# A change to a kernel

A Trainium2 kernel in Tile. Each change is traced through the code before it is run; then its result is given, and at the end why.

## The inputs

From the reference program:

~~~python
D_MODEL = 1024
BATCH = 1
SEQ = 1024
DEPTH = 1
GRID_W = 64
CTX_LEN = 256
D_HYENA = 512
HYENA_ORDER = 2
FILTER_EMB = 33
FILTER_WIDTH = 64
FILTER_TARGET = 1e-2
FAST_DECAY_PCT = 0.3
SLOW_DECAY_PCT = 1.5
N_HEADS = 4
HEAD_DIM = 64
D_ATTN = N_HEADS * 2 * HEAD_DIM
ROPE_BASE = 10000.0
Q_BLOCK = 128
D_FF = ((8 * D_MODEL + 3 * 256 - 1) // (3 * 256)) * 256
EPS = 1e-6
OFF_Q = (HYENA_ORDER + 1) * D_HYENA
OFF_K = OFF_Q + D_ATTN
OFF_V = OFF_K + D_ATTN
OFF_G = OFF_V + D_ATTN
N_COLS = OFF_G + 2 * D_MODEL
kernel_name = 'hybrid_hyena_diffattn_dit_block'
~~~

The reference program's inputs, by name, type and shape:

~~~text
x: float32 [1, 1024, 1024]
c: float32 [1, 1024]
ctx: float32 [1, 256, 1024]
c_ctx: float32 [1024]
w_ada: float32 [1, 1024, 6144]
b_ada: float32 [1, 6144]
g_mix_pre: float32 [1, 1024]
g_mix_post: float32 [1, 1024]
g_ffn_pre: float32 [1, 1024]
g_ffn_post: float32 [1, 1024]
w_in: float32 [1, 1024, 5120]
hy_conv_w: float32 [1, 3, 1536]
hy_conv_b: float32 [1, 1536]
hy_f_w1: float32 [1, 33, 64]
hy_f_b1: float32 [1, 64]
hy_f_w2: float32 [1, 64, 64]
hy_f_b2: float32 [1, 64]
hy_f_w3: float32 [1, 64, 2048]
hy_f_b3: float32 [1, 2048]
hy_f_freq: float32 [1, 64]
hy_bias: float32 [1, 2, 512]
lambda_q1: float32 [1, 64]
lambda_k1: float32 [1, 64]
lambda_q2: float32 [1, 64]
lambda_k2: float32 [1, 64]
att_subln_g: float32 [1, 128]
w_hy_up: float32 [1, 512, 1024]
w_att_up: float32 [1, 512, 1024]
w_out: float32 [1, 1024, 1024]
w_ffn_gate: float32 [1, 1024, 2816]
w_ffn_up: float32 [1, 1024, 2816]
w_ffn_down: float32 [1, 2816, 1024]
~~~

## The kernel

This version passes the check below. Parts that the changes do not touch are left out, as marked.

~~~python
import math
import numpy as np
import concourse.bass as bass
import concourse.tile as tile
from concourse import mybir
from concourse.masks import make_identity
F32 = mybir.dt.float32
F32R = mybir.dt.float32r
I32 = mybir.dt.int32
AF = mybir.ActivationFunctionType
ALU = mybir.AluOpType
AX = mybir.AxisListType
PSUM = bass.MemoryType.PSUM
DRAM = bass.MemoryType.DRAM
P = 128
L, D, C, DFF = 1024, 1024, 256, 2816
KD = D // P
NMIN = 40
NF = DFF // P
# ... lines 20 to 22 left out
NQUAD, NPAIR, NGEN = 4, 4, 8
# ... lines 24 to 27 left out
NHK, NUT = 3, 2
NKB = 3
NS, NTR = 3, 2
NHY = 6
FILL3 = ((10, 0), (1, 11), (2, 12), (3, 4, 5))
NGT = 16
NAB = 2
NGB = 12
UPO = (0, 0, 1, 1)
AP1 = 0
FCUT = (1, 0, 0, 0)
FCUT3 = (2, 2, 2, 0)
S0 = (0, 1, 4, 5)
S2 = (14, 16, 18, 20, 22)
S1 = (2, 4, 11, 13)
NHS = 12
NC11 = 3
LA = 1
DR = 1
SQB = 3
EPS = 1e-6
SQ = math.sqrt(0.5)
MAGIC = 12582912.0
RSQ0 = float(0x5F375A00)
PI2_A = 6.28125
PI2_B = float(np.float32(2 * math.pi - 6.28125))
LAM_INIT = 0.8 - 0.6
V_BADA, V_GMPRE, V_GMPOST, V_GFPRE, V_GFPOST = 0, 48, 56, 64, 72
V_CW, V_CB, V_DB, V_SUB = 80, 116, 128, 136
NV = 137
def block_kernel(tc, xT, ctxT, cvec, cT, wada1, wada, vecs, lamv, dbias, zT, fw1, fw2, fv, fw3, decay, mfs, mis, rope,
                 win, wup, wout, wgate, wupf, wdown, outT):
    nc = tc.nc
    V, A, G, T = nc.vector, nc.scalar, nc.gpsimd, nc.tensor
    HSE = V
    LO = [V]
    FE = ((V, V, G, V) * 2, (G, V, G, V, V, G, V, V))
    CE = ((V,), (V,), (V,), (V,), (V,))
    SE = (V,)
    QE = (V,)
    DAE = V
    DE = {p: (V,) for p in range(1, 8)}
    AE = (V,)
    M2ENG = V
    RENG, RLENG = V, G
    def tt(out, a, b, op, eng=None):
        (eng or V).tensor_tensor(out=out, in0=a, in1=b, op=op)
    def stt(out, a, s, b, op0, op1):
        V.scalar_tensor_tensor(out=out, in0=a, scalar=s, in1=b, op0=op0, op1=op1)
    def ts(out, a, s1, s2, op0, op1, eng=None):
        (eng or V).tensor_scalar(out=out, in0=a, scalar1=s1, scalar2=s2, op0=op0, op1=op1)
    def act(out, in_, func, bias=0.0, scale=1.0, **k):
        A.activation(out=out, in_=in_, func=func, bias=bias, scale=scale, **k)
    def f(ap):
        return ap.bitcast(F32)
    def rawdma(out, in_, eng=None):
        (eng or nc.sync).dma_start(out=f(out) if out.dtype == F32R else out,
                                   in_=f(in_) if in_.dtype == F32R else in_)
    import contextlib
    root = contextlib.ExitStack()
    def pool(name, bufs=1, side=None, **k):
        return tc.tile_pool(name=name, bufs=bufs, side=side, **k)
    cp = root.enter_context(pool("consts", side="left"))
    dp = root.enter_context(pool("scratch", space=DRAM))
    wp = root.enter_context(pool("wring", side="left"))
    ident = cp.tile([P, P], F32, name="ident")
    make_identity(nc, ident)
    ones = cp.tile([P, P], F32, name="ones")
    G.memset(ones, 1.0)
    vec = cp.tile([P, NV], F32, name="vec")
    nc.sync.dma_start(out=vec, in_=vecs)
    cols = cp.tile([P, 64], F32, name="cols")
    lamc = cp.tile([P, 4], F32, name="lamc")
    mcol = cp.tile([P, 48], F32, name="mcol")
    def wload_raw(src, nk=8):
        raw = wp.tile([P, nk * P], F32, tag="wraw", bufs=2, name="wraw")
        nc.sync.dma_start(out=raw if len(src.shape) == 2 else raw.rearrange("p (h q) -> p h q", h=2), in_=src)
        return raw
    def wload(src, nk=8, neng=None):
        return wsplit(wload_raw(src, nk), nk, neng)
    def wsplit(raw, nk=8, neng=None):
        hi = wp.tile([P, nk * P], F32R, tag="whi", bufs=2, name="whi")
        lo = wp.tile([P, nk * P], F32R, tag="wlo", bufs=2, name="wlo")
        A.copy(out=hi, in_=raw)
        tt(lo, raw, f(hi), ALU.subtract, neng or LO[0])
        return hi, lo
    def proj(ps, whi, wlo, xs, start=True, stop=True):
        n = len(xs)
        seq = [(whi, 0, k) for k in range(n)] + [(wlo, 0, k) for k in range(n)] + [(whi, 1, k) for k in range(n)]
        for i, (w, j, k) in enumerate(seq):
            T.matmul(out=ps, lhsT=w[:, k * P:(k + 1) * P], rhs=xs[k][j],
                     start=start and i == 0, stop=stop and i == len(seq) - 1)
    def silu_bc(dst, eng=None):
        (eng or nc.sync).dma_start(out=dst, in_=cvec.broadcast_to([P, D]))
        act(dst, dst, AF.Silu)
    def ada_tile(dstcol, sbc, j, tag_pool, nb=NWA):
        w = tag_pool.tile([P, D], F32, tag="wada", bufs=nb, name="wada_t")
        nc.sync.dma_start(out=w, in_=wada[j - 16])
        V.tensor_tensor_reduce(out=w, in0=w, in1=sbc, scale=1.0, scalar=vec[:, V_BADA + j:V_BADA + j + 1],
                               op0=ALU.mult, op1=ALU.add, accum_out=dstcol)
    def rsqrt_tail(r, m, q):
        ri = r.bitcast(I32)
        ts(ri, m.bitcast(I32), 1, None, ALU.logical_shift_right, ALU.bypass)
        ts(ri, ri, -1.0, RSQ0, ALU.mult, ALU.add)
        for _ in range(3):
            tt(q, r, m, ALU.mult)
            stt(q, q, -0.5, r, ALU.mult, ALU.mult)
            stt(r, q, 1.5, r, ALU.add, ALU.mult)
    def rstd_dg(pt, acc, n, dim, sp, tag, bufs, dtag="dg"):
        nb = n // P
        ss = pt.tile([P, 512], F32, tag=tag, bufs=bufs, name="ss")
        for b in range(nb):
            T.matmul(out=ss[:, b:b + 1], lhsT=acc[:, b * P:(b + 1) * P], rhs=ones[:, 0:1], start=True, stop=True)
        r = sp.tile([P, 4], F32, tag="rs", bufs=2, name="rs")
        m = sp.tile([P, 4], F32, tag="rs_m", bufs=2, name="rs_m")
        q = sp.tile([P, 4], F32, tag="rs_q", bufs=2, name="rs_q")
        ts(m[:, :nb], ss[:, :nb], 1.0 / dim, EPS, ALU.mult, ALU.add)
        rsqrt_tail(r[:, :nb], m[:, :nb], q[:, :nb])
        dg = sp.tile([P, n], F32, tag=dtag, bufs=1, name="dg")
        for b in range(nb):
            ts(dg[:, b * P:(b + 1) * P], ident, r[:, b:b + 1], None, ALU.mult, ALU.bypass)
        return dg
    def diag_bc(pt, dg, n, tag, bufs):
        bc = pt.tile([P, 512], F32, tag=tag, bufs=bufs, name="bc")
        T.matmul(out=bc[:, :n], lhsT=ones, rhs=dg, start=True, stop=True)
        return bc
    def rstd_bc(pt, acc, n, dim, sp, tag, bufs):
        return diag_bc(pt, rstd_dg(pt, acc, n, dim, sp, tag, bufs), n, tag, bufs)
    hstack = contextlib.ExitStack()
    hp = hstack.enter_context(pool("h", side="left"))
    h_hi = [None] * KD
    h_lo = [None] * KD
    kspec = [[dp.tile([P, 8, 512], F32, name=f"kspec{o}{c}") for c in range(2)] for o in range(2)]
    praw = [dp.tile([P, L], F32, name=f"praw{i}") for i in range(12)]
    graw = [dp.tile([P, L], F32, name=f"graw{i}") for i in range(16)]
    zs = [[dp.tile([P, L], F32R, name=f"zs{j}{i}") for i in range(4)] for j in range(2)]
    qs = [[dp.tile([P, L], F32R, name=f"qs{j}{i}") for i in range(4)] for j in range(2)]
    ks = [[dp.tile([P, L + C], F32R, name=f"ks{j}{i}") for i in range(4)] for j in range(2)]
    vs = [[dp.tile([P, 10, P], F32R, name=f"vs{j}{i}") for i in range(4)] for j in range(2)]
    ys = [dp.tile([P, L], F32, name=f"ys{i}") for i in range(4)]
    yn = [[dp.tile([P, L], F32R, name=f"yn{j}{i}") for i in range(3)] for j in range(2)]
    gstk = contextlib.ExitStack()
    gpl = gstk.enter_context(pool("gt", side="left"))
    pacc = gstk.enter_context(pool("pacc", bufs=2, side="right", space=PSUM))
    fstack = contextlib.ExitStack()
    fp = fstack.enter_context(pool("fft", side="right"))
    pf = fstack.enter_context(pool("pf", bufs=6, side="left", space=PSUM))
# ... lines 175 to 180 left out
    RE, IM = slice(0, 256), slice(256, 512)
    SLOT = {0: 0, 2: 1, 1: 2, 3: 3}
    def pm_i(out, a, b, sign):
        minus, plus = (ALU.subtract, ALU.add) if sign > 0 else (ALU.add, ALU.subtract)
# ... lines 185 to 188 left out
    def dft8_even(S, sign, out):
        t02, t13 = pair(), pair()
        tt(t02, S[:, 0::2], S[:, 1::2], ALU.add)
        tt(t13, S[:, 0::2], S[:, 1::2], ALU.subtract)
        tt(out[:, 0], t02[:, 0], t02[:, 1], ALU.add)
        tt(out[:, 1], t02[:, 0], t02[:, 1], ALU.subtract)
        pm_i(out[:, 2:4], t13[:, 0], t13[:, 1], sign)
    def dft8_odd(D, sign, out, d3neg=False):
        ab, U, Q = pair(), pair(), pair()
        tt(ab[:, 0], D[:, 2], D[:, 3], ALU.add if d3neg else ALU.subtract)
        tt(ab[:, 1], D[:, 2], D[:, 3], ALU.subtract if d3neg else ALU.add)
        pm_i(U, D[:, 0], D[:, 1], sign)
        pm_i(Q, ab[:, 0], ab[:, 1], sign)
        fl_ = lambda t: t.rearrange("p a b -> p (a b)")
        stt(fl_(out[:, 0:2]), fl_(Q), SQ, fl_(U), ALU.mult, ALU.add)
        stt(fl_(out[:, 2:4]), fl_(Q), -SQ, fl_(U), ALU.mult, ALU.add)
    def sd_from_psum(p0, p1, S, D, slot):
        xb = fp.tile([P, 512], F32, tag="xb", bufs=2, name="xb")
        A.copy(out=xb, in_=p1)
        tt(S[:, slot], p0, xb, ALU.add)
        tt(D[:, slot], p0, xb, ALU.subtract)
    def gscale(dst, gcol, sccol):
        ts(dst, sccol, 1.0, gcol, ALU.add, ALU.mult)
    fstk = contextlib.ExitStack()
    fl = fstk.enter_context(pool("filt", side="right"))
# ... lines 214 to 233 left out
        ap2 = [pacc.tile([P, 512], F32, tag="acc", name="ada_ps") for z in range(2)]
# ... lines 235 to 257 left out
    def sin_arg(ps, bcol):
        ys_ = fp.tile([P, 4, 512], F32, tag="quad", bufs=NQUAD, name="sy")
        y, kk = ys_[:, 0], ys_[:, 1]
# ... lines 261 to 267 left out
    ps = psf()
    for n in range(2):
        T.matmul(out=ps[n * 64:(n + 1) * 64, :], lhsT=w1, rhs=zt[:, n * 512:(n + 1) * 512], start=True, stop=True)
    act(hd1, sin_arg(ps, fvt[:, 0:1]), AF.Sin)
    ps = psf()
    for n in range(2):
        hs = slice(n * 64, (n + 1) * 64)
        T.matmul(out=ps[hs, :], lhsT=w2[hs, :], rhs=hd1[hs, :], start=True, stop=True)
# ... lines 276 to 278 left out
    A.copy(out=hd_hi, in_=hdf)
    tt(hd_lo, hdf, f(hd_hi), ALU.subtract)
    xk = []
    def load_x(ks):
        for k in ks:
            xk.append(hp.tile([P, L], F32, tag="hx", bufs=8, name="xk"))
            nc.sync.dma_start(out=xk[k], in_=xT[k])
    def matrices(dst, src, tile):
        d5 = dst.rearrange("p (j r) q m -> p j r (q m)", j=2)
        for r in (0, 2, 1, 3):
            raw = tile()
# ... lines 290 to 293 left out
        matrices(mf, mfs, lambda: wp.tile([P, 1024], F32, tag="wraw", bufs=2, name="mraw"))
# ... lines 295 to 298 left out
    def filter_spec(o, c):
# ... lines 300 to 305 left out
        A.copy(out=fh, in_=fr)
# ... lines 307 to 310 left out
        def make(r):
# ... lines 312 to 314 left out
            cs = slice(r * P, (r + 1) * P)
# ... lines 316 to 332 left out
        def sd(r, S, D):
            p0 = spec(r)
            p1 = spec(r + 4)
# ... lines 336 to 341 left out
    def x_stats():
        acc = fp.tile([P, L], F32, tag="quad", bufs=NQUAD, name="acc")
        act(acc, xk[0], AF.Square)
        for k in range(1, KD):
            sq = fp.tile([P, L], F32, tag="pair", bufs=NPAIR, name="sq")
# ... lines 347 to 354 left out
        for n in range(2):
            dg = gpl.tile([P, 512], F32, tag="gt", bufs=2, name="dg")
            for b in range(4):
                ts(dg[:, b * P:(b + 1) * P], ident, rq[:, 8 + n * 4 + b:9 + n * 4 + b], None, ALU.mult, ALU.bypass)
            bc = psf("bc")
            T.matmul(out=bc, lhsT=ones, rhs=dg, start=True, stop=True)
            bcs.append(bc)
    def x_scale(k):
        for n in range(2):
            sl = slice(n * 512, (n + 1) * 512)
# ... lines 365 to 369 left out
        A.copy(out=h_hi[k], in_=x)
# ... lines 371 to 404 left out
    def raw_tile(m, dst, ps_tile=None, gt_tile=None):
        whi, wlo = wload(win[m])
        for n in range(2):
            ps = ps_tile() if ps_tile else pacc.tile([P, 512], F32, tag="acc", name="ps")
# ... lines 409 to 412 left out
    start = dict(
        A=lambda: ada_ps.update({0: ada_rows(0)}), B=lambda: ada_ps.update({1: ada_rows(1)}),
# ... lines 415 to 417 left out
        G=lambda: [modulate(k) for k in range(4)], H=lambda: [modulate(k) for k in range(4, KD)],
# ... lines 419 to 428 left out
    def hyena_conv(m, dst):
        raw = yp.tile([P, L + 2], F32, tag="cv", bufs=1, name="cv")
# ... lines 431 to 435 left out
        act(dst, v(1), AF.Identity, bias=vec[:, V_CB + m:V_CB + m + 1], scale=w[1])
# ... lines 437 to 440 left out
    def fftconv(u, o, c, p, filler):
        by_r = lambda t: t.rearrange("p h (a r) -> p h r a", r=8)
        S, D_ = quad(), quad()
        for r in (0, 2, 1, 3):
            pt = psf()
# ... lines 446 to 460 left out
        def times_k(X, half):
            for b in range(2):
                kk = yp.tile([P, 2, 512], F32, tag="hk", bufs=NHK, name="kk")
# ... lines 464 to 499 left out
        H = quad()
# ... lines 501 to 504 left out
        H = quad()
# ... lines 506 to 509 left out
    def hyena_out(c, z):
        for h in range(2):
            hi = yp.tile([P, L], F32R, tag="hk", bufs=NHK, name="zhi")
            lo = yp.tile([P, L], F32R, tag="hk", bufs=NHK, name="zlo")
# ... lines 514 to 522 left out
    def raws(*ms):
        for m in ms:
            raw_tile(m, praw[m])
    tiles = [(m, praw[m]) for m in (2, 3, 6, 7, 8, 9, 10, 11)] + [(24 + j, graw[j]) for j in range(NGT)]
# ... lines 527 to 545 left out
    at = contextlib.ExitStack()
# ... lines 547 to 550 left out
    def pacc_tile(name="ps"):
        if pc:
            return pc[0].tile([P, 512], F32, tag="acc", name=name)
# ... lines 554 to 557 left out
        V.tensor_tensor_reduce(out=lamt[:, i * 128:i * 128 + 64], in0=lamt[:, i * 128:i * 128 + 64],
                               in1=lamt[:, i * 128 + 64:i * 128 + 128], scale=1.0, scalar=0.0,
                               op0=ALU.mult, op1=ALU.add, accum_out=lamc[:, i:i + 1])
# ... lines 561 to 568 left out
    def v_out(hd, vT, t0, nt):
        pt = pa.tile([P, 512], F32, tag="tr", bufs=NTR, name="pt")
# ... lines 571 to 574 left out
        A.copy(out=vh[:, :nt * P], in_=pt[:, :nt * P])
# ... lines 576 to 579 left out
        ps = pacc_tile()
# ... lines 581 to 583 left out
        A.copy(out=kh[:, :C], in_=ps[:, :C])
# ... lines 585 to 588 left out
        ps = pacc_tile()
        proj(ps[:, :C], whi, wlo, chx)
        vT = ap.tile([P, 512], F32, tag="raw", bufs=3, name="vT")
        A.copy(out=vT[:, :C], in_=ps[:, :C])
        v_out(hd, vT, 8, 2)
    def qk_tile(m, dst, ctx=None):
        whi, wlo = wload(win[m])
        for n in range(2):
            sl = slice(n * 512, (n + 1) * 512)
            ps = pacc_tile()
            proj(ps, whi, wlo, hx[n])
            sw = ap.tile([P, 512], F32, tag="raw", bufs=3, name="sw")
# ... lines 601 to 605 left out
            hi = ap.tile([P, 512], F32R, tag="hl", bufs=6, name="qhi")
            lo = ap.tile([P, 512], F32R, tag="hl", bufs=6, name="qlo")
# ... lines 608 to 613 left out
    def v_tile(hd, ctx=None):
        whi, wlo = wload(win[20 + hd])
# ... lines 616 to 618 left out
            vT = ap.tile([P, 512], F32, tag="raw", bufs=3, name="vT")
# ... lines 620 to 637 left out
    bc = rstd_bc(pa, csq[:, 0], C, D, xp, "tr", NTR)
# ... lines 639 to 643 left out
        A.copy(out=c_hi[:, k], in_=cx[:, k])
# ... lines 645 to 660 left out
    def load_head(hd):
        KS = []
        for i in range(2):
            KS.append(a2.tile([P, L + C], F32R, tag="KS", bufs=NKB, name="KS"))
            for j in range(2):
                rawdma(KS[i][j * 64:(j + 1) * 64], ks[j][hd][i * 64:(i + 1) * 64])
        VH = a2.tile([P, 10, P], F32R, tag="VH", bufs=NKB, name="VH")
        VL = a2.tile([P, 10, P], F32R, tag="VH", bufs=NKB, name="VL")
        rawdma(VH, vs[0][hd])
        rawdma(VL, vs[1][hd])
        return KS, VH, VL
    def attn_group(hd, hl, qg, mid):
        KS, VH, VL = hl
        Q = []
        for j in range(2):
            q = a2.tile([P, 2, 256], F32R, tag="Q", bufs=4, name="Q")
            src = qs[j][hd][:, qg * 256:(qg + 1) * 256].rearrange("(i d) t -> d i t", i=2)
            for z in range(2):
                rawdma(q[z * 64:(z + 1) * 64], src)
            Q.append(q)
        av = []
        for qt in range(2):
            st_ = a2.tile([P, 12], F32, tag="st", bufs=4, name="st_")
            pp = []
            for i in range(2):
                pr = a2.tile([P, L + C], F32, tag="P", bufs=NP, name="pr")
                prev = None
                for c, (c0, cn) in enumerate(((0, 512), (512, 512), (1024, 256))):
                    S = psS.tile([P, 512], F32, tag="S", bufs=NS, name="S")
                    for j in range(2):
                        T.matmul(out=S[:, :cn], lhsT=Q[j][:, i, qt * P:(qt + 1) * P],
                                 rhs=KS[i][:, c0:c0 + cn], start=j == 0, stop=j == 1)
                    mc = st_[:, 6 + 3 * i + c:7 + 3 * i + c]
                    V.tensor_scalar(out=pr[:, c0:c0 + cn], in0=S[:, :cn], scalar1=-0.125, scalar2=prev,
                                    op0=ALU.mult, op1=ALU.min, accum_out=mc)
                    prev = mc
                act(pr, pr, AF.Exp, bias=prev, scale=-1.0, accum_out=st_[:, 2 + i:3 + i])
                pp.append(pr)
            V.reciprocal(out=st_[:, 4:6], in_=st_[:, 2:4])
            tt(st_[:, 5:6], st_[:, 5:6], neglam, ALU.mult)
            act(pp[1], pp[1], AF.Copy, scale=st_[:, 5:6])
            stt(pp[0], pp[0], st_[:, 4:5], pp[1], ALU.mult, ALU.add)
            av.append(pp[0])
# ... lines 704 to 706 left out
        for kp in range(5):
            pt = pa.tile([P, 512], F32, tag="tr", bufs=NTR, name="pt")
            for b in range(2):
                for qt in range(2):
                    kt = 2 * kp + b
                    T.transpose(out=pt[:, b * 256 + qt * P:b * 256 + (qt + 1) * P],
                                in_=av[qt][:, kt * P:(kt + 1) * P], identity=ident)
            ah = a2.tile([P, 512], F32R, tag="ah", bufs=2, name="ah")
            al = a2.tile([P, 512], F32R, tag="al", bufs=3, name="al")
            A.copy(out=ah, in_=pt)
            tt(al, pt, f(ah), ALU.subtract)
            for b in range(2):
                kt = 2 * kp + b
                xs = slice(b * 256, (b + 1) * 256)
                T.matmul(out=pv[:, :256], lhsT=VH[:, kt], rhs=ah[:, xs], start=kt == 0, stop=False)
                T.matmul(out=pv[:, :256], lhsT=VL[:, kt], rhs=ah[:, xs], start=False, stop=False)
                T.matmul(out=pv[:, :256], lhsT=VH[:, kt], rhs=al[:, xs], start=False, stop=kt == 9)
        ov = a2.tile([P, 256], F32, tag="ov", bufs=2, name="ov")
        A.copy(out=ov, in_=pv[:, :256])
        nc.sync.dma_start(out=ys[hd][:, qg * 256:(qg + 1) * 256], in_=ov)
        sq = a2.tile([P, 256], F32, tag="osq", bufs=1, name="osq")
        act(sq, pv[:, :256], AF.Square)
        for qt in range(2):
            T.matmul(out=pv[:, 256 + qt:257 + qt], lhsT=sq[:, qt * P:(qt + 1) * P], rhs=ones[:, 0:1],
                     start=True, stop=True)
        c0 = hd * 8 + qg * 2
        V.tensor_copy(out=ssall[:, c0:c0 + 2], in_=pv[:, 256:258])
    ms_ = contextlib.ExitStack()
    left = {}
    def open_mix():
        hstack.close()
        zp = ms_.enter_context(pool("zmix", side="left"))
# ... lines 739 to 741 left out
        zq = left["zs"].enter_context(pool("zq", side="left"))
        left["z"] = [[zq.tile([P, L], F32R, name=f"z{j}{i}") for i in range(4)] for j in range(2)]
        for j in range(2):
            for i in range(4):
                rawdma(left["z"][j][i], zs[j][i])
    def up_tile(m, b, src, acc_pool):
        whi, wlo = wload(wup[m][:, b * 512:(b + 1) * 512], 4)
        mix = left["mix"][m]
        for n in range(2):
            sl = slice(n * 512, (n + 1) * 512)
            g = []
            for j in range(2 * b):
                g.append(left["gp"].tile([P, 512], F32, tag="g", bufs=NGB, name="g"))
                nc.sync.dma_start(out=g[j], in_=graw[j * 8 + m][:, sl])
            ps = acc_pool()
            proj(ps, whi, wlo, [(src[0][k][:, sl], src[1][k][:, sl]) for k in range(4)])
            yield n, sl, g, ps, mix
    def hy_up(m, acc_pool):
        for n, sl, g, ps, mix in up_tile(m, 0, left["z"], acc_pool):
            A.copy(out=mix[:, sl], in_=ps)
    def y_rstd(hd, pool_):
        cs = slice(hd * 8, hd * 8 + 8)
        w = pool_.tile([P, 24], F32, tag="yrs", bufs=2, name="yrs")
        ts(w[:, 0:8], ssall[:, cs], 1.0 / P, EPS, ALU.mult, ALU.add)
        rsqrt_tail(w[:, 8:16], w[:, 0:8], w[:, 16:24])
        ts(rs[:, cs], w[:, 8:16], 1.0 - LAM_INIT, None, ALU.mult, ALU.bypass)
    def y_scale(hd, n, yr, dg, bcp):
        for b in range(4):
            c0 = hd * 8 + n * 4 + b
            ts(dg[:, b * P:(b + 1) * P], ident, rs[:, c0:c0 + 1], None, ALU.mult, ALU.bypass)
        T.matmul(out=bcp, lhsT=ones, rhs=dg, start=True, stop=True)
        stt(yr, yr, vec[:, V_SUB:V_SUB + 1], bcp, ALU.mult, ALU.mult)
    def y_norm(hd):
        y_rstd(hd, a2)
        for n in range(2):
            sl = slice(n * 512, (n + 1) * 512)
            yr = ap.tile([P, 512], F32, tag="raw", bufs=3, name="yr")
            nc.sync.dma_start(out=yr, in_=ys[hd][:, sl])
            dg = ap.tile([P, 512], F32, tag="t1", bufs=2, name="dg")
            y_scale(hd, n, yr, dg, pacc_tile())
            hi = ap.tile([P, 512], F32R, tag="hl", bufs=6, name="yhi")
            lo = ap.tile([P, 512], F32R, tag="hl", bufs=6, name="ylo")
            A.copy(out=hi, in_=yr)
            tt(lo, yr, f(hi), ALU.subtract)
            rawdma(yn[0][hd][:, sl], hi)
            rawdma(yn[1][hd][:, sl], lo)
    rs = cp.tile([P, 32], F32, name="rs32")
# ... lines 789 to 791 left out
    for j in range(NGT, 16):
        gt_tile = lambda: ap.tile([P, 512], F32, tag="raw", bufs=3, name="gt")
        fill[(j - NGT) % 3].append(lambda j=j: raw_tile(24 + j, graw[j], pacc_tile, gt_tile))
    LO[0] = G
# ... lines 796 to 803 left out
            parts = [[(lambda q=q: hy_up(q, pacc_tile)) if q < 8 else (lambda q=q: y_norm(q - 10)) for q in qs_]
                     for qs_ in FILL3]
        for qg in range(4):
            fs = parts[qg]
            cut = FCUT3[qg] if hd == NH - 1 else FCUT[qg]
            attn_group(hd, hl, qg, fs[:cut])
            for fn in fs[cut:]:
                fn()
    y_rstd(NH - 1, cp)
    at.close()
    LO[0] = V
    mx = contextlib.ExitStack()
# ... lines 816 to 822 stand in the diff
    yr = mp.tile([P, L], F32, name="yr")
    nc.sync.dma_start(out=yr, in_=ys[NH - 1])
    for hd in range(NH - 1):
        for j in range(2):
            rawdma(yt_[j][hd], yn[j][hd])
    for n in range(2):
        dg = mp.tile([P, 512], F32, tag="dg", bufs=2, name="dg")
        sl = slice(n * 512, (n + 1) * 512)
        y_scale(NH - 1, n, yr[:, sl], dg, pacc2("bcp"))
    A.copy(out=yt_[0][NH - 1], in_=yr)
    tt(yt_[1][NH - 1], yr, f(yt_[0][NH - 1]), ALU.subtract)
    for m in range(NHY, 8):
        hy_up(m, pacc2)
# ... lines 836 to 838 left out
    left["gp"] = yst.enter_context(pool("gates", side="right"))
    def att_up(m):
        for n, sl, g, ps, mix in up_tile(m, 1, yt_, pacc2):
            act(g[0], g[0], AF.Sigmoid)
            act(g[1], g[1], AF.Sigmoid)
            tt(mix[:, sl], mix[:, sl], g[0], ALU.mult)
            tt(g[1], g[1], ps, ALU.mult)
            tt(mix[:, sl], mix[:, sl], g[1], ALU.add)
            A.copy(out=mixh[m][:, sl], in_=mix[:, sl])
            tt(mixl[m][:, sl], mix[:, sl], f(mixh[m][:, sl]), ALU.subtract)
            yield
    for m in range(0, 8, 2):
        ups = [att_up(m), att_up(m + 1)]
        for i in UPO if m == 6 else (0, 0, 1, 1):
            next(ups[i])
# ... lines 854 to 860 stand in the diff
    sc3 = mp.tile([P, D], F32, name="sc3")
    silu_bc(sc3)
    jobs = list(range(16 + NA1, 48))
    def xc(name):
        return rt.tile([P, 512], F32, tag="xc", bufs=16, name=name)
    def split_tile(pool_, tag, bufs):
        return [pool_.tile([P, 512], F32R, tag=tag, bufs=bufs, name=tag) for _ in range(2)]
    def sq_acc(accq, src, first, sp_, tag="sqt", eng=V):
        if first:
            act(accq, src, AF.Square)
        else:
            s = sp_.tile([P, 512], F32, tag=tag, bufs=SQB if tag == "sqt" else 1, name="sqt")
            act(s, src, AF.Square)
            tt(accq, accq, s, ALU.add, eng)
    def post_norm(bc, outs, gcol, x_in, after):
        for k in range(KD):
# ... lines 877 to 884 stand in the diff
        A.copy(out=pair_[0], in_=src)
        tt(pair_[1], src, f(pair_[0]), ALU.subtract, eng)
    om_of = [None, None]
    accq_of = [None, None]
# ... lines 889 to 905 stand in the diff
            if n == 0:
                X0[k] = split_tile(rt, "hfa", 16)
                act(X0[k][0], xh[n][k], AF.Identity, bias=sh)
                stt(X0[k][1], xh[n][k], sh, f(X0[k][0]), ALU.add, ALU.subtract)
            else:
                act(xh[n][k], xh[n][k], AF.Identity, bias=sh)
        yield
    for n in range(2):
        sl = slice(n * 512, (n + 1) * 512)
        accq_of[n] = accq = mp.tile([P, 512], F32, tag="accq", bufs=2, name="accq")
        for k in range(KD):
            nc.sync.dma_start(out=xh[n][k], in_=xT[k][:, sl])
        late = []
        om_of[n] = om = []
        for m in range(8):
            whi, wlo = wload(wout[m])
            ps = bank()
            proj(ps, whi, wlo, [(mixh[k][:, sl], mixl[k][:, sl]) for k in range(8)])
            sq_acc(accq, ps, m == 0, mp)
            late.append(ps)
            if n == 1 and m in S0:
                next(mid)
            if n == 0 or m >= S0[3]:
                for q in late:
                    o = mp.tile([P, 512], F32, tag="om", bufs=8, name="om")
                    A.copy(out=o, in_=q)
                    om.append(o)
                late = []
            for j in jobs[:NA2 if n == 0 else 1]:
                ada_tile(cols[:, j:j + 1], sc3, j, mp, NWB)
            jobs = jobs[NA2 if n == 0 else 1:]
        if n == 0:
            mid = between(0)
            tt(mcol[:, 16:24], vec[:, V_GMPOST:V_GMPOST + 8], cols[:, 16:24], ALU.mult)
            stt(mcol[:, 24:32], cols[:, 32:40], 1.0, vec[:, V_GFPRE:V_GFPRE + 8], ALU.add, ALU.mult)
        else:
            tt(mcol[:, 32:40], vec[:, V_GFPOST:V_GFPOST + 8], cols[:, 40:48], ALU.mult)
    mx.close()
    ff = contextlib.ExitStack()
    gp = ff.enter_context(pool("ffn", side="right"))
    NH2 = NF // 2
    class Sets:
        n = 0
        def add(self, src, eng=None):
            c = slice(self.n % 2 * 512, self.n % 2 * 512 + 512)
            if self.n % 2 == 0:
                self.t = [wp.tile([P, 1024], F32R, tag=t, bufs=2, name=t) for t in ("whi", "wlo")]
            self.n += 1
            hi, lo = self.t[0][:, c], self.t[1][:, c]
            A.copy(out=hi, in_=src)
            tt(lo, src, f(hi), ALU.subtract, eng or V)
            return hi, lo
    sets = Sets()
    def product(ps, w, xs):
        seq = [(0, 0, k) for k in range(4)] + [(0, 1, k) for k in range(4)] + [(1, 0, k) for k in range(4)]
        for i, (a, b, k) in enumerate(seq):
            T.matmul(out=ps, lhsT=w[a][:, k * P:(k + 1) * P], rhs=xs[k][b],
                     start=i == 0, stop=i == 11)
# ... lines 964 to 979 stand in the diff
    def fin11(j, b):
# ... lines 981 to 994 stand in the diff
            pr = split_tile(pool_, tag, bufs)
            split_to(pr, src[k], engs[k % len(engs)])
            out.append(pr)
        return out
    def combine(dst, a, b):
        for k in range(4):
            tt(dst[k], a[k], b[k], ALU.subtract)
    XT = {1: X0[0:4], 2: X0[4:8]}
    fcp = []
    def combos():
        B11, B21, B12, B22 = xh[0][0:4], xh[0][4:8], xh[1][0:4], xh[1][4:8]
        for k in range(4):
            act(B11[k], B11[k], AF.Identity, bias=cols[:, 24 + k:25 + k])
        combine(B11, B12, B11)
        XT[5] = operand(gp, "hfb", 16, B11, CE[0])
        yield
        combine(B12, B22, B12)
        XT[7] = operand(gp, "hfb", 16, B12, CE[1])
        yield
        XT[3] = operand(fc, "hfc", 24, B22, CE[2])
        yield
        combine(B22, B22, B11)
        XT[6] = operand(fc, "hfc", 24, B22, CE[3])
        yield
        for k in range(4):
            act(B21[k], B21[k], AF.Identity, bias=cols[:, 28 + k:29 + k])
        combine(B21, B21, B22)
# ... lines 1022 to 1036 stand in the diff
        tt(A21, A11, A21, ALU.subtract)
# ... lines 1038 to 1051 stand in the diff
            wset[g] = sets.add(src[j][p], SE[p % len(SE)] if g >= nhead else HSE)
# ... lines 1053 to 1088 stand in the diff
    for g in range(LA):
        need(g)
    for g, (j, p) in enumerate(flat):
        if g in S1:
            next(mid)
            if g == S1[3]:
                ws_.close()
                fc = ff.enter_context(pool("ffc", side="left"))
                RA, RB, RC = (rt, "hfa", 16), (gp, "hfb", 16), (fc, "hfc", 24)
                mix = combos()
        if g in S2:
            next(mix)
        if g < nhead and p == 2 and j + 2 < NHS:
            src[j + 2] = prep(j + 2, True)
        if g == nhead - LA:
            src[0] = prep(0)
        if g >= nhead and p == 7 and j + 1 < NJ:
# ... lines 1106 to 1112 stand in the diff
            keep[p] = xc("kp") if j < NHS else gp.tile([P, 512], F32, tag="p1", bufs=NHS, name="kp")
            A.copy(out=keep[p], in_=b)
        elif p == 2:
            fin11(j, b)
        elif p == 3:
            b3 = b
        elif p == 6:
            u2 = p1.pop(j)
            tt(u2, u2, b, ALU.add)
            tt(keep[5], keep[5], u2, ALU.add)
            tt(u2, u2, keep[7], ALU.add)
            tt(keep[7], keep[7], keep[5], ALU.add)
            out_block(j, 3, keep[7])
            tt(keep[5], keep[5], b3, ALU.add)
            out_block(j, 1, keep[5])
# ... lines 1128 to 1185 stand in the diff
    root.close()
def f32r(v):
    b = v.astype(np.float32).view(np.uint32)
    return ((b + 0x7FF + ((b >> 12) & 1)) & np.uint32(0xFFFFF000)).view(np.float32)
def _constants():
    t = np.linspace(0.0, 1.0, L, dtype=np.float32)
    w = (np.float32(2.0 * math.pi / L) * np.arange(L, dtype=np.float32))[:, None]
    fr = np.linspace(1e-4, 15, 16, dtype=np.float32)[None, :]
    z = np.concatenate([t[:, None], np.cos(fr * w), -np.sin(fr * w)], axis=-1).astype(np.float32)
    perm = (8 * np.arange(128)[None, :] + np.arange(8)[:, None]).reshape(-1)
    zT = np.ascontiguousarray(z[perm].T)
    deltas = np.abs(np.linspace(math.log(1e-2) / 1.5, math.log(1e-2) / 0.3, 512, dtype=np.float32))
# ... lines 1198 to 1202 left out
    for r in range(8):
        th = 2 * np.pi * np.outer(8 * a + r, a + 0.5) / 2048
        mf[r, :, 0], mf[r, :, 1] = np.cos(th), -np.sin(th)
        mi[r, :, 0], mi[r, :, 1] = np.cos(th.T) / 1024, -np.sin(th.T) / 1024
    def halves(m):
        m = m.reshape(2, 4, 128, 256)
        hi = f32r(m)
        return np.ascontiguousarray(np.stack([hi, f32r(m - hi)], axis=3).transpose(1, 2, 0, 3, 4)).reshape(4, 128, 1024)
# ... lines 1211 to 1221 left out
def _layout(i):
    c = np.ascontiguousarray
    cat = np.concatenate
    def colv(v):
        return v.reshape(-1, P).T
# ... lines 1227 to 1230 left out
    a["xT"] = c(i["x"][0].T).reshape(KD, P, L)
    a["ctxT"] = c(i["ctx"][0].T.reshape(KD, P, C).transpose(1, 0, 2))
    a["cvec"] = i["c"].reshape(1, D)
    a["cT"] = c(np.stack([colv(i["c"]), colv(i["c_ctx"])], axis=2))
    a["wada1"] = c(i["w_ada"][0][:, :2048].reshape(KD, P, 2, 2, 512).transpose(3, 0, 1, 2, 4)).reshape(2, KD, P, D)
    a["wada"] = c(i["w_ada"][0][:, 2048:].T).reshape(32, P, D)
# ... lines 1237 to 1248 left out
    a["wdown"] = mtiles(i["w_ffn_down"][0])
    return a
_ARGS = ["xT", "ctxT", "cvec", "cT", "wada1", "wada", "vecs", "lamv", "dbias", "zT", "fw1", "fw2", "fv", "fw3", "decay", "mfs", "mis", "rope",
         "win", "wup", "wout", "wgate", "wupf", "wdown"]
def kernel(**inputs):
# ... lines 1254 to 1259 left out
    for name in _ARGS:
        arr = np.ascontiguousarray(vals[name])
        arrays[name] = arr
        args.append(nc.dram_tensor(name, arr.shape, mybir.dt.from_np(arr.dtype), kind="ExternalInput").ap())
    out = nc.dram_tensor("outT", (KD, P, L), F32, kind="ExternalOutput").ap()
# ... lines 1265 to 1267 left out
    o = r.results[0]["outT"].reshape(D, L)
    return np.ascontiguousarray(o.T).reshape(1, L, D)
~~~

## The check

Each version is built for the chip and then run in the instruction-level simulator with its race detector on. The run must end, and the outputs must be finite and agree with the reference within bounds. A version can fail by a data race, a semaphore race, a deadlock, NaN or inf, wrong values, a read of memory that it has not written, or a refusal by the build. The simulator fills memory that was never written with NaN and refuses most reads of bytes that still belong to an earlier tile. Tile gives a tile its slot at its first write; tiles of one tag take their slots in the order in which the code first writes them, while other ready work may be reordered; a deadlock over slots is found when the kernel is built. The race detector takes semaphore waits and drains, with what follows from them, as order. Queue order serves between TensorE's matmuls and transposes, except in the row-tile case below; on another engine it does not order a compute instruction's write after an earlier compute instruction's read, whatever the distance. It also counts as data races, when nothing orders them, two engines on one PSUM bank and 32-partition quadrant, reads included; two matmuls from different row tiles of one tiling mode into one bank and quadrant; and two Pool instructions in which different Q7 cores both read or both write the same 16 partitions, the cores being counted from each operand's start partition. A wait on an engine's compute instruction covers its earlier compute instructions. Most reads of SBUF or PSUM bytes last written under another tensor's name are refused, padding included.

## Change 1, to the kernel above

~~~diff
--- before.py
+++ after.py
@@ -816,7 +816,7 @@
     mk = mx.enter_context(pool("mixkeep", side="right"))
     yst = contextlib.ExitStack()
     mp = yst.enter_context(pool("mix", side="right"))
-    pacc = root.enter_context(pool("pacc2", bufs=8, space=PSUM))
+    pacc = root.enter_context(pool("pacc2", bufs=6, space=PSUM))
     def pacc2(name="ps"):
         return pacc.tile([P, 512], F32, tag="acc", name=name)
     yt_ = [[mp.tile([P, L], F32R, name=f"y{j}{i}") for i in range(4)] for j in range(2)]
@@ -854,7 +854,7 @@
     yst.close()
     ms_.close()
     def bank(name="ps"):
-        return pacc.tile([P, 512], F32, tag="acc", bufs=8, name=name)
+        return pacc.tile([P, 512], F32, tag="acc", bufs=6, name=name)
     rt = root.enter_context(pool("tail", side="left"))
     ws_ = contextlib.ExitStack()
     mp = ws_.enter_context(pool("out", side="left"))
@@ -877,8 +877,8 @@
             stt(outs[k], outs[k], mcol[:, gcol + k:gcol + k + 1], bc, ALU.mult, ALU.mult)
             tt(outs[k], outs[k], x_in[k], ALU.add)
             after(k)
-    x2d = [dp.tile([P, L], F32, name=f"x2d{k}") for k in range(KD)]
-    ad = [dp.tile([P, L], F32, name=f"ad{m}") for m in range(NF)]
+    x2d = dp.tile([P, KD, L], F32, name="x2d")
+    ad = [[dp.tile([P, L], F32R, name=f"ad{j}{m}") for m in range(NF)] for j in range(2)]
     xh = [[xc("xh") for k in range(KD)] for n in range(2)]
     X0 = [None] * KD
     def split_to(pair_, src, eng):
@@ -889,17 +889,17 @@
     def between(n):
         sl = slice(n * 512, (n + 1) * 512)
         om = om_of[n]
-        dg = rstd_dg(pacc, accq_of[n], 512, D, mp, "acc", 8)
+        dg = rstd_dg(pacc, accq_of[n], 512, D, mp, "acc", 6)
         yield
         acc2 = mp.tile([P, 512], F32, tag="accq", bufs=2, name="accq")
         def after(k):
             sq_acc(acc2, om[k], k == 0, mp, eng=QE[k % len(QE)])
-            nc.sync.dma_start(out=x2d[k][:, sl], in_=om[k])
-        post_norm(diag_bc(pacc, dg, 512, "acc", 8), om, 16, xh[n], after)
+            nc.sync.dma_start(out=x2d[:, k, sl], in_=om[k])
+        post_norm(diag_bc(pacc, dg, 512, "acc", 6), om, 16, xh[n], after)
         yield
-        dg = rstd_dg(pacc, acc2, 512, D, mp, "acc", 8)
+        dg = rstd_dg(pacc, acc2, 512, D, mp, "acc", 6)
         yield
-        bc = diag_bc(pacc, dg, 512, "acc", 8)
+        bc = diag_bc(pacc, dg, 512, "acc", 6)
         for k in range(KD):
             stt(xh[n][k], om[k], mcol[:, 24 + k:25 + k], bc, ALU.mult, ALU.mult)
             sh = cols[:, 24 + k:25 + k]
@@ -964,16 +964,27 @@
     wgu = (wgate, wupf)
     p1 = {}
     c11 = {}
-    STD = (8, 9, 10, 19, 20, 21)
+    KS2 = []
+    for i in range(0, NH2 - 1, 2):
+        KS2 += [(i, i + 1), (i + NH2, i + NH2 + 1)]
+    KS2.append((NH2 - 1, NF - 1))
     A_of = [{}, {}]
-    def std_weights(m):
-        return wload_raw(wdown[m].rearrange("p (h q) -> p h q", h=2)[:, :, 8 * P:11 * P], 6)
-    def std_load(q):
-        n, k = q // 6, STD[q % 6]
-        raw = xc("araw")
-        nc.sync.dma_start(out=raw, in_=ad[k][:, n * 512:(n + 1) * 512])
-        A_of[n][k] = split_tile(*(RA if q < 4 else RB))
-        split_to(A_of[n][k], raw, AE[q % len(AE)])
+    def down_load(n, i):
+        if n == 0:
+            ring = (rt, "xc", 16) if i < 8 else (gp, "hfb", 16) if i < 16 else (rt, "hfa", 16)
+        else:
+            ring = (rt, "hfa", 16) if i < 2 else (fc, "hfc", 24) if i < 14 else (rt, "xc", 16)
+        A_of[n][i] = split_tile(*ring)
+        for j in range(2):
+            rawdma(A_of[n][i][j], ad[j][KS2[i // 2][i % 2]][:, n * 512:(n + 1) * 512])
+    def hidden(g, t, k, sl):
+        tt(g, g, t, ALU.mult)
+        hi = t.bitcast(F32R)
+        A.copy(out=hi, in_=g)
+        lo = g.bitcast(F32R)
+        tt(lo, g, f(hi), ALU.subtract)
+        rawdma(ad[0][k][:, sl], hi)
+        rawdma(ad[1][k][:, sl], lo)
     def keep1(j, b):
         p1[j] = gp.tile([P, 512], F32, tag="p1", bufs=NHS, name="p1")
         A.copy(out=p1[j], in_=b)
@@ -981,14 +992,11 @@
         i, mat = j // 2, j % 2
         c = gp.tile([P, 512], F32, tag="c11", bufs=NC11, name="c11")
         tt(c, p1[j], b, ALU.add)
-        if j >= NF:
-            nc.sync.dma_start(out=dacc[(j - NF) // 4][(j - NF) % 4][:, 0:512], in_=c)
-        elif mat == 0:
+        if mat == 0:
             c11[i] = c
             act(c, c, AF.Silu)
         else:
-            tt(c11[i], c11[i], c, ALU.mult)
-            nc.sync.dma_start(out=ad[i][:, 0:512], in_=c11[i])
+            hidden(c11[i], c, i, slice(0, 512))
     def operand(pool_, tag, bufs, src, engs):
         out = []
         for k in range(4):
@@ -1022,15 +1030,10 @@
         XT[4] = operand(fc, "hfc", 24, B21, CE[4])
         yield
     def prep(j, head=False):
-        if j < NF:
-            r0 = wload_raw(wgu[j % 2][j // 2])
-            if head:
-                return {1: r0[:, 0:512], 2: r0[:, 512:1024]}
-            r1 = wload_raw(wgu[j % 2][j // 2 + NH2])
-        else:
-            c, o = divmod(j - NF, 4)
-            r0, r1 = [wload_raw(wdown[m].rearrange("p (h q) -> p h q", h=2)[:, :, c * 512:(c + 1) * 512])
-                      for m in (o, o + 4)]
+        r0 = wload_raw(wgu[j % 2][j // 2])
+        if head:
+            return {1: r0[:, 0:512], 2: r0[:, 512:1024]}
+        r1 = wload_raw(wgu[j % 2][j // 2 + NH2])
         A11, A12, A21, A22 = r0[:, 0:512], r0[:, 512:1024], r1[:, 0:512], r1[:, 512:1024]
         s1, s2, s4 = [fc.tile([P, 512], F32, tag=f"s{q}", bufs=1, name=f"s{q}") for q in (1, 2, 4)]
         tt(s1, A21, A22, ALU.add)
@@ -1038,14 +1041,12 @@
         tt(s2, s1, A11, ALU.subtract)
         tt(s4, A12, s2, ALU.subtract)
         return {1: A11, 5: s1, 7: A21, 6: s2, 2: A12, 3: s4, 4: A22}
-    NJ = NF + 8
+    NJ = NF
     order = (1, 5, 7, 2, 3, 6, 4)
     flat = [(2 * i + q, p) for i in range(NHS // 2) for p in (1, 2) for q in range(2)]
     nhead = len(flat)
     flat += [(j, p) for j in range(NJ) for p in (order if j >= NHS else order[1:3] + order[4:])]
     src, wset, keep, blk = {}, {}, {}, {}
-    dacc = [[dp.tile([P, L], F32, name=f"dacc{c}{m}") for m in range(8)] for c in range(2)]
-    XD = {}
     def need(g):
         if g < len(flat):
             j, p = flat[g]
@@ -1053,36 +1054,24 @@
     def out_block(j, q, t):
         i, mat = j // 2, j % 2
         sl = slice(q % 2 * 512, q % 2 * 512 + 512)
-        if j >= NF:
-            c, o = divmod(j - NF, 4)
-            nc.sync.dma_start(out=dacc[c][o + 4 * (q // 2)][:, sl], in_=t)
-        elif mat == 0:
+        if mat == 0:
             act(t, t, AF.Silu)
             blk[i, q] = t
         else:
-            g = blk.pop((i, q))
-            tt(g, g, t, ALU.mult)
-            nc.sync.dma_start(out=ad[i + NH2 * (q // 2)][:, sl], in_=g)
-    def down_raws(c):
-        R = {}
-        for q in range(4):
-            R[q] = []
-            for k in range(4):
-                R[q].append(xc("araw"))
-                nc.sync.dma_start(out=R[q][k], in_=ad[NH2 * (q // 2) + 4 * c + k][:, q % 2 * 512:q % 2 * 512 + 512])
-        return R
-    def down_set(p, R):
-        B11, B12, B21, B22 = [R[q] for q in range(4)]
-        if p == 5:
-            combine(B11, B12, B11)
-        elif p == 7:
-            combine(B12, B22, B12)
-        elif p == 6:
-            combine(B11, B22, B11)
-        elif p == 4:
-            combine(B21, B21, B11)
-        raw = {1: B11, 5: B11, 7: B12, 2: B21, 3: B22, 6: B11, 4: B21}[p]
-        return operand(*{1: RA, 2: RA, 5: RB, 7: RB}.get(p, RC), raw, DE[p])
+            hidden(blk.pop((i, q)), t, i + NH2 * (q // 2), sl)
+    pieces = [(n, z, q) for n in range(2) for z in range(2) for q in range(NH2)]
+    raws, wdn = {}, {}
+    def down_raw(t):
+        if t < len(pieces):
+            n, z, q = pieces[t]
+            raws[t] = wp.tile([P, 1024], F32, tag="wraw", bufs=2, name="wraw")
+            dst = raws[t].rearrange("p (m k c) -> p m k c", m=4, k=2)
+            for kk, k in enumerate(KS2[q]):
+                nc.sync.dma_start(out=dst[:, :, kk],
+                                  in_=wdown[4 * z:4 * z + 4, :, k * P:(k + 1) * P].rearrange("m p c -> p m c"))
+    def down_split(t):
+        if t < len(pieces):
+            wdn[t] = [v.rearrange("p (m k c) -> p k m c", m=4, k=2) for v in wsplit(raws.pop(t))]
     mid = between(1)
     for j in range(2):
         src[j] = prep(j, True)
@@ -1106,7 +1095,7 @@
             src[j + 1] = prep(j + 1)
         need(g + LA)
         b = bank("pj")
-        product(b, wset.pop(g), XT[p] if j < NF else XD[(j - NF) // 4][p])
+        product(b, wset.pop(g), XT[p])
         if p == 1:
             keep1(j, b)
         elif p in (5, 7):
@@ -1128,58 +1117,93 @@
         else:
             tt(u2, u2, b, ALU.add)
             out_block(j, 2, u2)
-        if (j, p) in ((NF - 2, DR), (NF + 2, DR)):
-            R = down_raws(max(0, (j - NF) // 4 + 1))
-        if j in (NF - 1, NF + 3):
-            XD.setdefault((j - NF + 1) // 4, {})[p] = down_set(p, R)
-        if (j, p) == (NJ - 1, 6):
-            dpre = [std_weights(m) for m in range(2)]
-        if (j, p) == (NJ - 1, 4):
-            dpre = [wsplit(r, 6) for r in dpre]
-        if j == NJ - 1 and p in (1, 5, 7):
-            for z in (0, 4, 8):
-                if p == {0: 1, 4: 5, 8: 7}[z]:
-                    for q in range(z, z + 4):
-                        std_load(q)
-    def final(n, om, x2, accq):
-        sl = slice(n * 512, (n + 1) * 512)
-        dg = rstd_dg(pacc, accq, 512, D, fc, "acc", 8, "s4")
+        if 14 <= j < 18 and p in (5, 2):
+            down_load(0, 2 * (j - 14) + (p == 2))
+        if j == NF - 1 and p == 3:
+            for i in range(8, 16):
+                down_load(0, i)
+    ssq = gp.tile([P, 512], F32, tag="c11", bufs=NC11, name="ssq")
+    gbc = [fc.tile([P, 512], F32, tag=f"s{q}", bufs=1, name="gbc") for q in (1, 2)]
+    om = {}
+    def down_gain():
+        for z in range(2):
+            dg = fc.tile([P, 512], F32, tag="s4", bufs=1, name="dg")
+            for k in range(4):
+                ts(dg[:, k * P:(k + 1) * P], ident, mcol[:, 32 + 4 * z + k:33 + 4 * z + k], None, ALU.mult, ALU.bypass)
+            A.copy(out=gbc[z], in_=diag_bc(pacc, dg, 512, "tr", 2))
+    def final(n, last):
+        s, r, m, q = [ssq[:, 16 * n + 4 * i:16 * n + 4 * i + 4] for i in (0, 16, 24, 32)]
+        tt(m, s, ssq[:, 16 * n + 4:16 * n + 8], ALU.add)
+        ts(m, m, 1.0 / D, EPS, ALU.mult, ALU.add)
+        rsqrt_tail(r, m, q)
+        dg = fc.tile([P, 512], F32, tag="s4", bufs=1, name="dg")
+        for b in range(4):
+            ts(dg[:, b * P:(b + 1) * P], ident, r[:, b:b + 1], None, ALU.mult, ALU.bypass)
         yield
-        bc = diag_bc(pacc, dg, 512, "acc", 8)
-        for k in range(KD):
-            stt(om[k], om[k], mcol[:, 32 + k:33 + k], bc, ALU.mult, ALU.mult)
-            tt(om[k], om[k], x2[k], ALU.add, FE[n][k])
-            nc.sync.dma_start(out=outT[k][:, sl], in_=om[k])
-        yield
+        for b in range(4):
+            cs = slice(n * 512 + b * P, n * 512 + (b + 1) * P)
+            for z in range(2):
+                pt = bank("pt") if last else pacc.tile([P, 512], F32, tag="tr", bufs=2, name="pt")
+                for k in range(4):
+                    T.matmul(out=pt[:, k * P:(k + 1) * P], lhsT=om[n, b, z][:, k * P:(k + 1) * P],
+                             rhs=dg[:, b * P:(b + 1) * P], start=True, stop=True)
+                x2 = x2t[n, b, z]
+                tt(x2, x2, pt, ALU.add)
+                nc.sync.dma_start(out=outT[4 * z:4 * z + 4, :, cs].rearrange("k p c -> p k c"),
+                                  in_=x2.rearrange("p (k c) -> p k c", k=4))
+            yield
+    x2t = {}
+    def load_x2(n):
+        for b in range(4):
+            for z in range(2):
+                x2t[n, b, z] = gp.tile([P, 512], F32, tag="hfb", bufs=16, name="x2")
+                nc.sync.dma_start(out=x2t[n, b, z].rearrange("p (k c) -> p k c", k=4),
+                                  in_=x2d[:, 4 * z:4 * z + 4, n * 512 + b * P:n * 512 + (b + 1) * P])
+    for t in range(2):
+        down_raw(t)
+    down_split(0)
+    for i in range(16, 20):
+        down_load(0, i)
     done = iter(())
-    late = []
-    for n in range(2):
-        sl = slice(n * 512, (n + 1) * 512)
-        om, x2 = [], []
-        accq = gp.tile([P, 512], F32, tag="c11", bufs=NC11, name="accq")
-        for m in range(8):
-            d0, d1 = [gp.tile([P, 512], F32, tag="p1", bufs=NHS, name="dacc_t") for _ in range(2)]
-            nc.sync.dma_start(out=d0, in_=dacc[0][m][:, sl])
-            nc.sync.dma_start(out=d1, in_=dacc[1][m][:, sl])
-            whi, wlo = dpre.pop(0) if dpre else wsplit(std_weights(m), 6)
-            tt(d0, d0, d1, ALU.add, DAE)
-            ps = bank()
-            proj(ps, whi, wlo, [A_of[n][k] for k in STD])
-            if n == 1 and m < 2:
+    for t, (n, z, q) in enumerate(pieces):
+        down_raw(t + 2)
+        down_split(t + 1)
+        if q == 0:
+            acc = [bank() for b in range(4)]
+        w = wdn.pop(t)
+        steps = [(kk, i) for i in range(3) for kk in range(2)]
+        steps = [(b, *u) for b in range(4) for u in steps] if q == NH2 - 1 else [(b, *u) for u in steps for b in range(4)]
+        for b, kk, i in steps:
+            T.matmul(out=acc[b].rearrange("p (m c) -> p m c", m=4),
+                     lhsT=A_of[n][2 * q + kk][i == 1][:, b * P:(b + 1) * P], rhs=w[i == 2][:, kk],
+                     start=q == 0 and (kk, i) == (0, 0), stop=q == NH2 - 1 and (kk, i) == (1, 2))
+        if n == 0 and z == 0:
+            if q == 1:
+                for i in range(20, 22):
+                    down_load(0, i)
+                down_gain()
+            elif 2 <= q < 9:
+                for i in range(2):
+                    down_load(1, 2 * (q - 2) + i)
+        if n == 0 and z == 1 and 5 <= q < 9:
+            for i in range(2):
+                down_load(1, 14 + 2 * (q - 5) + i)
+        if n == 1 and z == 0:
+            if q == 0:
+                load_x2(0)
                 next(done)
-            late.append((m, ps, d0))
-            if n == 0 or m > 0:
-                for mm, q, d in late:
-                    o = xc("om")
-                    tt(o, q, d, ALU.add)
-                    sq_acc(accq, o, mm == 0, fc, "s2")
-                    om.append(o)
-                late = []
-            if m == 4:
-                for k in range(KD):
-                    x2.append(xc("x2"))
-                    nc.sync.dma_start(out=x2[k], in_=x2d[k][:, sl])
-        done = final(n, om, x2, accq)
+            elif q in (3, 4, 5, 6):
+                next(done)
+            elif q == 8:
+                load_x2(1)
+        if q == NH2 - 1:
+            for b in range(4):
+                sq = gp.tile([P, 512], F32, tag="c11", bufs=NC11, name="sq")
+                act(sq, acc[b], AF.Square, accum_out=ssq[:, 16 * n + 4 * z + b:16 * n + 4 * z + b + 1])
+                om[n, b, z] = gp.tile([P, 512], F32, tag="p1", bufs=NHS, name="om")
+                tt(om[n, b, z], acc[b], gbc[z], ALU.mult)
+            if z == 1:
+                done = final(n, n == 1)
     for _ in done:
         pass
     ff.close()
~~~

### Trace

1. Hunks in order, no judgement.
   - `pacc2` pool default goes from `bufs=8` to `bufs=6`, and `bank()` for tag "acc" goes from 8 to 6.
   - `x2d` becomes one DRAM tile `[P, KD, L]`, and `ad` becomes a hi/lo pair of F32R DRAM tiles.
   - `between`: both `rstd_dg` and both `diag_bc` calls pass 6 on tag "acc", and the x2d store is re-indexed.
   - `STD`, `std_weights` and `std_load` go. `KS2`, `down_load` (rings xc, hfb, hfa, hfc) and `hidden` come.
   - `fin11`, `prep`, `out_block` and `NJ` lose the down-projection branches. `dacc`, `XD`, `down_raws` and `down_set` go. `pieces`, `down_raw` and `down_split` come.
   - The main loop issues `down_load` at j = 14..17 and j = 21.
   - The tail is rewritten with tokens on partitions: four accumulators in "acc", `gbc`, `ssq`, a "tr" tag of 2 banks, matmuls against `dg`, and stores to outT.

2. PSUM total. Tag "acc" has 6 one-bank slots and tag "tr" has `bufs=2`. That is 8 banks of 2 KiB per partition, and the Trainium skill's PSUM page gives 8 banks. Space closes.

3. Uses of "acc" with 6 slots before the output projection. `hy_up` and `att_up` hold one `ps` per step, and each is read by a copy or `tt` soon after. `UPO` interleaves no held banks, since each generator step reads its `ps` before yielding. `y_scale` takes one bank for `bcp`. This closes.

4. Output projection, n = 0. For every m, `ps = bank()` is followed by `sq_acc(accq, ps, ...)`, and because `n == 0` the late list is drained at once by `o = mp.tile(... tag="om", bufs=8 ...)` and `A.copy(out=o, in_=q)`. After m = 7 no accumulator bank is still needed, and eight "om" tiles fill all eight "om" slots. They stay live, because `between(0)` reads `om = om_of[0]`.

5. Output projection, n = 1. Draining happens only `if n == 0 or m >= S0[3]`. With `S0 = (0, 1, 4, 5)` that is m >= 5, and `next(mid)` stands before the drain. Question: how many "acc" banks are live at each `next(mid)`?
   - m = 0: ps0 live. The first `next(mid)` runs `rstd_dg`, whose `ss` is a second bank, freed after `ts(m[:, :nb], ss[:, :nb], ...)`.
   - m = 1: ps0 and ps1 live. The second `next(mid)` runs `diag_bc`, a third bank, freed after `post_norm`. That call updates `om[k]` in place and stores it to x2d.
   - m = 2 and 3: ps0..ps3 live.
   - m = 4: ps0..ps4, five live. The third `next(mid)` runs `rstd_dg` on `acc2`. Its `ss` takes the sixth bank and is freed after its `ts`, which depends on no late tile.
   - m = 5: ps5 takes the sixth bank, and its `proj` writes it. `late` is now [ps0..ps5], six banks. The fourth `next(mid)` runs `bc = diag_bc(pacc, dg, 512, "acc", 6)`, which needs a seventh.

6. Can one of ps0..ps5 be released before `bc` gets a slot? Each has three kinds of accessor: the matmuls of its `proj`, the Square in `sq_acc`, and `A.copy(out=o, in_=q)` in the drain. The copy is a real later reader in the code, so the tile's release depends on it. That copy writes a new "om" tile. All eight "om" slots belong to `om_of[0]`.

7. Can an "om" slot be freed before `bc` is written? `om_of[0][k]` is last read by `stt(xh[n][k], om[k], mcol[:, 24 + k:25 + k], bc, ALU.mult, ALU.mult)` inside `between(0)`, after the fourth resume. That read takes `bc` as an operand, so it follows the matmul that first writes `bc`. Every k in 0..7 has this read, so no "om" slot is free earlier.

8. Can reordering avoid it? Tiles of one tag get their slots in the order of their first writes in the code: ps4, ss, ps5, bc, ps6. So `bc` cannot go ahead of ps5, and ps5 cannot give up its slot. The cycle is: `bc` waits for the release of one of ps0..ps5; that release waits for its copy into `o`; `o` waits for the release of an old om tile; that release waits for the stt that reads `bc`. All four edges come from printed lines. With eight banks the count was seven at this point, so a slot remained; with six none does. The "tr" banks are a separate tag and `diag_bc` asks for "acc", so the two extra banks do not help.

9. Does anything in the diff shift these points? `S0`, the `late` logic and `bufs=8` of "om" are untouched. The `mid` here is `between(0)`, created at the end of n = 0, with four yields in the order used above. The finding stands.

10. `between(1)`, resumed at `S1 = (2, 4, 11, 13)`. In that phase each `bank("pj")` is read right after its product, except `b3`, held from p = 3 to p = 6. Those entries start after the head (`nhead` = 24), so the last resume at g = 13 meets no held `b3`. This closes.

11. Tail rings. `down_load(0, 0..7)` takes 16 "xc" slots at j = 14..17. "xc" last held `xh` and head `keep` tiles, used for j < NHS = 12. i = 8..15 take 16 "hfb" slots after XT[5] and XT[7]. i = 16..21 take 12 "hfa" slots, and n = 1, i < 2, the last 4. n = 1, i = 2..13 take 24 "hfc" slots, and i = 14..21 take 16 "xc" slots from z = 1, q = 5, after A_of[0][0..7] was read at q <= 3. The counts close.

12. Tail accumulators. Each of the four has its own bank, and its first matmul has `start` at q = 0, (kk, i) = (0, 0), covering all 512 columns. Evacuation writes "p1" tiles: 8 for n = 0 plus 4 for n = 1, z = 0 make 12 = NHS. The last four wait for `final(0)`, whose steps at q = 3..6 precede them. With two spare banks the next four accumulators wait only for evacuation. This closes.

13. Tail layout. The accumulator is tokens by (m, c). The product of `om[:, k*P:(k+1)*P]` as lhsT with diagonal `dg` gives channels by scaled tokens, matching the x2 tile and the outT store. `ad` and `x2d` are written under the names later read. No fault found.

14. Weighing. The only fault found is the slot cycle at n = 1, m = 5. It does not depend on timing, and slot deadlocks are found when the kernel is built, ahead of any simulation. The forecast is a deadlock: seven "acc" banks needed at `bc`, six available, with release barred by the full "om" ring.

Verdict before the run: it deadlocks (chance of passing: 4 in 100).

### Result

The version deadlocked.

~~~text
DeadlockException: Deadlock detected!
Tile om_9438 (needed by I-9439, InstTensorCopy from kernel.py::931) is waiting for a slot of tag 'om' (without tag= or offset=, a tile's tag is its name) of pool 'out' (bufs=8); all of that tag's slots are held by om_8791, om_8830, om_8869, om_8908, om_8947, om_8986, om_9025, om_9064.
Tile bc_9396 (needed by I-9397, InstMatmult from kernel.py::152) is waiting for a slot of tag 'acc' of pool 'pacc2' (bufs=6); all of that tag's slots are held by ps_9086, ps_9146, ps_9232, ps_9269, ps_9306, ps_9368.
Tile whi_9540 (needed by I-9542, InstTensorCopy from kernel.py::955) is waiting for a slot of tag 'whi' (without tag= or offset=, a tile's tag is its name) of pool 'wring' (bufs=2); all of that tag's slots are held by whi_9455, whi_9494.
Tile wraw_9605 (needed by I-9606, InstDMACopy from kernel.py::104) is waiting for a slot of tag 'wraw' (without tag= or offset=, a tile's tag is its name) of pool 'wring' (bufs=2); all of that tag's slots are held by wraw_9536, wraw_9538.
If the tiles on a line above must be live at the same time, raise bufs= for their tag or give some of them another tag.
  line 1289, in kernel: with tile.TileContext(nc) as tc:
~~~

## Trying a fix

Steps 5 to 8 found this: `bc_9396` is the seventh "acc" tile at m = 5, behind six `ps`, and `om_9438` closes the cycle. The `whi` and `wraw` lines only queue behind it. A repair must run the fourth resume with five held; `S0` sets both resumes and drain.

~~~diff
--- before.py
+++ after.py
@@ -38,5 +38,5 @@
 FCUT = (1, 0, 0, 0)
 FCUT3 = (2, 2, 2, 0)
-S0 = (0, 1, 4, 5)
+S0 = (0, 1, 3, 4)
 S2 = (14, 16, 18, 20, 22)
 S1 = (2, 4, 11, 13)
~~~

At m = 3 four `ps` are held and `ss` is the fifth. At m = 4 five are held and `bc` takes the sixth slot; its readers then free the "om" slots, so the drain can start. All six banks are used, without slack, but `ps` of m = 5 can follow the first release. Six plus two banks still fill PSUM. The main risk is a fault in the rewritten tail that the build never reached; its counts close on recount. Chance of passing: 86 in 100.

The patched version passed the check.

The pass confirms that the slot cycle is gone. The run also built and checked the rewritten tail, with all its changed lines together and none alone. The patch cures the fault, and the split of six "acc" and two "tr" banks stays whole. Before the run it was said that a repair must run the fourth resume with five held; that is too strict. Fewer held banks would serve as well, and a spare "om" slot, which was not tried, could break the cycle at another edge, since a copy could then release a held bank for `bc`. The third and fourth resumes and the start of the drain come one m earlier, and at the fourth resume no "acc" bank is spare. The patched version was not run on a chip.

## Why change 1 failed

The rule is Tile's, as the check states it: a tile gets its slot at its first write, tiles of one tag in code order, and a cycle of waits for slots is found at build. Before the change, eight "acc" slots protected the unchanged schedule: the fourth resume of `between(0)` needed seven, so one was left and the delayed drain could wait for the "om" slots.

On a chip. The build stops while the instructions are being ordered, so no program exists and nothing reaches a chip.

The trace in hindsight. Steps 5 to 8 decided it, and they hold. The result settles the doubt about reordering in step 8: `bc` did not get ahead of the sixth ps tile.

The failing build stopped before steps 10 to 13 on the tail could be tested. The patched version keeps that tail as the change wrote it, with tag "tr" and `ssq` in tag "c11", and it passed. That bears out those steps as a whole, though no run tested one of them alone. The low chance given before the run was well placed, since the cycle rests on slot counts and not on timing.

To carry over. When a change lowers the slot count of a tag, in PSUM or in SBUF, recount the live tiles at every point between a tile's first write and its delayed last use, generator resumes included. Check also whether that last use itself needs a slot that is freed only by a consumer of the tile that is waiting.
